# A change to a kernel

A Trainium2 kernel in raw Bass. Each change is traced through the code before it is run; then its result is given, and at the end why.

## The inputs

From the reference program:

~~~python
D_MODEL = 1024
BATCH = 1
SEQ = 256
DEPTH = 4
N_MIXERS = 3
D_FF = 4 * D_MODEL
Q_BLOCK = 128
ROPE_BASE = 10000.0
EPS = 1e-6
NEG_INF = -1e30
MLA_HEADS = 8
MLA_Q_RANK = 256
MLA_KV_RANK = 128
MLA_NOPE = 128
MLA_ROPE = 64
MLA_V = 128
SB_HEADS = 16
SB_HEAD_DIM = D_MODEL // SB_HEADS
RET_HEADS = 4
RET_KEY_DIM = D_MODEL // RET_HEADS
RET_VAL_DIM = 2 * D_MODEL // RET_HEADS
RET_CHUNK = 128
N_MLA_LAYERS = (DEPTH + 2) // 3
N_SB_LAYERS = (DEPTH + 1) // 3
N_RET_LAYERS = DEPTH // 3
DEPTH_2 = 2
GRID_W = 64
CTX_LEN = 256
HEAD_DIM = 128
FNET_GROUPS = 4
FNET_GROUP_DIM = 64
FNET_WIDTH = FNET_GROUPS * FNET_GROUP_DIM
GQA_Q_HEADS = 6
GQA_KV_HEADS = 2
GQA_GROUP = GQA_Q_HEADS // GQA_KV_HEADS
AB_IN_WIDTH = FNET_WIDTH + (GQA_Q_HEADS + 2 * GQA_KV_HEADS) * HEAD_DIM
AB_OUT_WIDTH = FNET_WIDTH + GQA_Q_HEADS * HEAD_DIM
ROPE_THETA = 10000.0
NA_HEADS = 8
NA_WIDTH = NA_HEADS * HEAD_DIM
NA_KH = 8
NA_KW = 16
NA_ROWS_PER_BLOCK = Q_BLOCK // GRID_W
NEG_INF_2 = -1e30
def setup_inputs(seed=0):
    out = dict(first_inputs(seed))
    for name, value in second_inputs(seed + 1).items():
        if name != "x":
            out[name + "_2"] = value
    return out
def setup_inputs(seed=0):
    import zlib
    import numpy as np
    out = dict(_drawn_inputs(seed))
    spreads = {}
    factors = {'mla_q_norm': 4.48,
     'ret_gn_g': 3.344,
     'ctx_2': 3.941,
     'b_mod_2': 2.79,
     'ab_q_norm_2': 8.0,
     'ab_k_norm_2': 8.0,
     'na_rpb_2': 8.0}
    for name, (base, spread) in spreads.items():
        noise = np.random.default_rng([zlib.crc32(name.encode()), seed]).standard_normal(out[name].shape)
        drawn = base * np.exp(spread * noise) if base else spread * noise
        out[name] = __import__('jax').numpy.asarray(drawn.astype(out[name].dtype))
    for name, factor in factors.items():
        out[name] = (out[name] * factor).astype(out[name].dtype)
    return out
~~~

## The kernel

This version passes the check below. Parts that the changes do not touch are left out, as marked.

~~~python
from contextlib import ExitStack
import numpy as np
import concourse.bass as bass
import concourse.mybir as mybir
P = 128
D = 1024
DC = D // P
T = 256
TC = 512
FF = 4096
DEPTH, DEPTH_2 = 4, 2
MODS = 6 * DC
EPS = 1e-6
NEG = -1e30
MLA_H, MLA_NOPE, MLA_ROPE, MLA_V = 8, 128, 64, 128
SB_H, SB_D = 16, 64
# ... lines 17 to 19 left out
EXPERTS, TOP_K, EXP_D, ROUTE_SCALE = 64, 8, 256, 2.5
DN_ALPHA = (2 * DEPTH_2) ** 0.25
BANKS = 8
SLOTS = 8
PIECE = 2048
# ... lines 25 to 40 left out
class Phase:
    def __init__(self, banks, pieces, turns=1, fills=None):
        self.banks, self.pieces, self.turns, self.fills = banks, pieces, turns, fills or turns
    def fill(self, k, turn=0):
        b = self.banks[k]
        return b, self.base[b] + self.banks[:k].count(b) + 1 + self.banks.count(b) * turn
    def piece(self, j, turn=0):
        p = self.first + j
        return p % SLOTS, p // SLOTS + 1 + (self.pieces // SLOTS) * turn, p
# ... lines 50 to 68 left out
def plan():
    order = {}
# ... lines 71 to 100 left out
    for l in range(DEPTH_2):
# ... lines 102 to 106 left out
        else:
            order["na_in", l] = Phase([0, 1, 2, 3] + [4, 5, 6, 7, 0, 1, 2, 3] + [4, 5, 6, 7] * 2, 12)
# ... lines 109 to 118 stand in the diff
            order["moe_turn", l] = Phase(list(range(8)), 0)
# ... lines 120 to 124 left out
    base, first = [0] * BANKS, 0
    for ph in order.values():
        ph.base, ph.first = list(base), first
# ... lines 128 to 132 left out
def mod_plan():
# ... lines 134 to 138 left out
    piece = step = add = 0
    done, out = {}, {}
# ... lines 141 to 144 left out
        first = {}
# ... lines 146 to 157 left out
        add += sum(adds) * n_turns
# ... lines 159 to 165 stand in the diff
class Passes(Phase):
# ... lines 167 to 169 left out
    def fill(self, k, turn=0):
        b = self.banks[k]
        return b, self.base[b] + self.nth[k, turn]
def summed_order(n):
    order = [(SLOT, k) for k in range(4)] + [(ROWS_T + half, k) for k in range(2) for half in range(2)] + [(HIDDEN, 0)]
# ... lines 175 to 178 left out
    def __init__(self, ranks, first=0):
        self.ranks, self.first = ranks, first
# ... lines 181 to 190 left out
        self.order, last = [], {}
        for k, part in steps:
# ... lines 193 to 196 left out
        self.last = last
# ... lines 198 to 203 left out
    first = three_for_two(0) + pair(32) + pair(34) + three_for_two(2) + pair(36) + pair(38)
# ... lines 205 to 216 left out
    rows, caps = (TC, T)[l], MOE[l].cap
# ... lines 218 to 220 left out
        for (low, used), blocks in best.items():
# ... lines 222 to 230 left out
MOE = moe_rounds()
MOD_PLAN, MOD_PIECES = mod_plan()
PLAN, PIECES = plan()
# ... lines 234 to 240 left out
def build(nc, stream, mod_stream, vec_d, tab_d, x_d, ctx_d, pos_d, out_d, h2_d, ff_d):
    ctx = ExitStack()
    with ctx:
# ... lines 244 to 248 left out
        X = sb("X", [P, DC, TC])
        H = sb("H", [P, DC, TC])
# ... lines 251 to 256 left out
        zeros = sb("zeros", [P, TC])
        stat = sb("stat", [P, 4, TC])
        mod = sb("mod", [P, DEPTH, MODS])
        gains = sb("gains", [P, DEPTH, 4, DC])
        mod2 = sb("mod2", [P, DEPTH_2, MODS, 2])
        scale2 = sb("scale2", [P, DEPTH_2, 2, DC, 2])
        cond = sb("cond", [P, DC, 3])
        att_stat = sb("att_stat", [P, 3, UNITS])
        route_s = sb("route_s", [P, 32])
# ... lines 266 to 272 left out
        ps = ctx.enter_context(nc.psum_tensor("ps", [P, BANKS, TC], F32))
        def V(name, i=0, n=1):
            a = VEC[name][0] + i
            return vec[:, a:a + n]
        ident, ones_d, rot = tab[:, 0:P], tab[:, P:2 * P], tab[:, 2 * P:3 * P]
# ... lines 278 to 282 left out
        MU, STD, RSTD = stat[:, 0, :], stat[:, 1, :], stat[:, 2, :]
        def region(at, *shape):
            n = int(np.prod(shape))
            v = arena[:, at:at + n]
            if len(shape) == 2:
                v = v.rearrange("p (a b) -> p a b", a=shape[0])
            elif len(shape) == 3:
                v = v.rearrange("p (a b c) -> p a b c", a=shape[0], b=shape[1])
            return v
        piece_full = [sem(f"piece_full{s}") for s in range(SLOTS)]
        piece_used = [sem(f"piece_used{s}") for s in range(SLOTS)]
        filled = [sem(f"filled{b}") for b in range(BANKS)]
        drained = [sem(f"drained{b}") for b in range(BANKS)]
# ... lines 296 to 307 left out
        mod_first_full = [sem(f"mod_first_full{i}") for i in range(4)]
# ... lines 309 to 319 left out
        x_added = sem("x_added")
# ... lines 321 to 340 left out
        hm_dve = sem("hm_dve")
# ... lines 342 to 346 left out
        ln_scaled = sem("ln_scaled")
        ln_ready = sem("ln_ready")
# ... lines 349 to 359 left out
        h2_stored = sem("h2_stored")
        ff_set = sem("ff_set")
# ... lines 362 to 373 left out
        def wait_filled(eng, ph, k, turn=0):
            b, n = ph.fill(k, turn)
            eng.wait_ge(filled[b], n)
            return b
        def wait_drained(eng, ph, k, turn=0):
            b, n = ph.fill(k, turn)
            eng.wait_ge(drained[b], n)
        def chained(eng, done):
            count = [0]
            def link(ins):
                count[0] += 1
                ins.then_inc(done, 1)
                eng.wait_ge(done, count[0])
# ... lines 387 to 409 left out
        mod_w, mod_first, mod_mla = region(9216, 2, 4, TC), region(0, 8, 4, TC), YS[:, :].rearrange("p (h c n) -> p h c n", h=2, c=4)
        mod_out_at = (1024, 3072, 6144, 10752, 12800, 1024)
# ... lines 412 to 418 stand in the diff
        o_twice, o_key, o_rest = (region(10880 + EXPERTS * i, EXPERTS) for i in range(3))
        o_expert, o_caps = region(6912, EXPERTS), region(6912 + EXPERTS, EXPERTS)
        o_mine, o_place = route_s[:, 24:25], route_s[:, 25:26]
        e_x, e_xt, e_g, e_h = region(7936, 2, D), region(9984, 2, DC, P), region(12032, 2, EXP_D), region(12544, 2, EXP_D)
# ... lines 423 to 435 left out
        def slot(ph, j, turn=0):
# ... lines 437 to 524 left out
        def _(sp):
# ... lines 526 to 537 left out
            for n in range(6):
                if n >= 2:
                    sp.wait_ge(mod_step, MOD_PLAN["mla", 0]["step"] + 4 * (n - 1))
                mods(("mla", 0), n // 2, n % 2)
            sp.dma_start(X[:, :, T:TC], ctx_d).then_inc(ctx_loaded, 16)
# ... lines 543 to 548 stand in the diff
                for j, (r, part) in enumerate(MOE[l].order):
                    p = first + j
                    e = sp.value_load(expert_order[0:1, r:r + 1], min_val=0, max_val=EXPERTS - 1)
                    sp.wait_ge(piece_used[p % SLOTS], p // SLOTS)
# ... lines 553 to 556 left out
            with sp.Fori(1, whole) as i:
                for s in range(SLOTS):
                    sp.wait_ge(piece_used[s], i)
                    sp.dma_start(ring[:, s, :], stream[bass.ds(i * SLOTS + s, 1)].rearrange("a p n -> p (a n)"))\
                        .then_inc(piece_full[s], 16)
            at = whole * SLOTS
# ... lines 563 to 568 stand in the diff
            sp.wait_ge(stored, 16)
            for s in range(SLOTS):
                sp.wait_ge(piece_full[s], 16 * ((PIECES - s + SLOTS - 1) // SLOTS))
        @block.tensor
        def _(pe):
            mm = nc.tensor.matmul
            def take(ph, j, turn=0):
                s, n, p = ph.piece(j, turn)
                pe.wait_ge(piece_full[s], n * 16)
                return ring[:, s, :], None if p == 0 and isinstance(turn, int) and turn == 0 else piece_used[(p - 1) % SLOTS]
            def bank(ph, k, turn=0):
                b, n = ph.fill(k, turn)
                if not isinstance(n, int) or n > 1:
                    pe.wait_ge(drained[b], n - 1)
                return ps[:, b, :], filled[b]
            def products(out, pairs, filled_sem=None, used=None, waits=None):
                for i, (lhs, rhs) in enumerate(pairs):
                    if waits:
                        waits(i)
                    m = mm(out, lhs, rhs, start=(i == 0), stop=(i == len(pairs) - 1))
                    if i == 0 and used is not None:
                        m.then_inc(used, 1)
                if filled_sem is not None:
                    m.then_inc(filled_sem, 1)
# ... lines 593 to 658 left out
            def keep_warm(b, count=7):
                for _ in range(count):
                    mm(ps[:, b, 0:T], ones_d, zeros[:, 0:T], start=True, stop=True)
# ... lines 662 to 903 left out
            def wait_latent(n):
                return lambda c: pe.wait_ge(hm_dve, 8 * n + c + 1)
            def wait_context(n):
                return lambda c: pe.wait_ge(hm_pool, 8 * n + c + 1)
# ... lines 908 to 991 left out
            def layer_norm(m, cols, y, ks):
# ... lines 993 to 999 left out
                for c in range(DC):
                    pe.wait_ge(ln_sq, 8 * m + c + 1)
# ... lines 1002 to 1027 stand in the diff
                    for d in range(nb):
                        mm(out[:, d * EXPERTS:nb * EXPERTS], ones if d else tri,
                           e_sel[:, 0:nb - d, :].rearrange("p a e -> p (a e)"), start=(d == 0), stop=(d == nb - 1))
                    products(out[:, nb * EXPERTS:(nb + 1) * EXPERTS], [(ones, e_sel[:, tb, :]) for tb in range(nb)], full)
                def routing_turned():
                    wait_drained(pe, head, 2 * nb + RANKED)
                    out, full = bank(head, 2 * nb + TURNED)
                    for tb in range(nb):
                        m = nc.tensor.transpose(out[:, tb * P:(tb + 1) * P], by_expert[:, tb, :], ident)
                    m.then_inc(full, 1)
                def in_order():
                    pe.wait_ge(placed, l + 1)
                    out, full = bank(head, 2 * nb + SORTED)
# ... lines 1041 to 1069 stand in the diff
                    if k >= len(rounds):
# ... lines 1071 to 1076 left out
                def rows_turned(k, half):
                    if k >= len(rounds):
                        return
                    pe.wait_ge(gathered[k % 2], 16 * ((before + k) // 2 + 1))
                    out, full = bank(ph, ROWS_T + half, k)
                    for c in range(4):
                        at = (4 * half + c) * P
                        m = nc.tensor.transpose(out[:, c * P:(c + 1) * P], e_x[:, k % 2, at:at + P], ident)
                    m.then_inc(full, 1)
                def weights(k, part):
                    views = []
                    for r in rounds[k].ranks:
                        p = ph.first + plan_.order.index((r, part))
# ... lines 1090 to 1096 stand in the diff
                def used_up(k, part, r, m):
# ... lines 1098 to 1142 left out
                def summed_rows(k, half):
# ... lines 1144 to 1150 left out
                    for tb in range(nb):
                        m = mm(ps[:, 2 * tb + half, :], t_spread[:, k % 2, tb * P:(tb + 1) * P], e_y[:, k % 2, half * 512:(half + 1) * 512],
                               start=False, stop=(k == len(rounds) - 1))
                        if k == len(rounds) - 1:
# ... lines 1155 to 1195 stand in the diff
                        gate_up(k + 1)
# ... lines 1197 to 1269 left out
        def _(act):
# ... lines 1271 to 1279 left out
            def drain(ph, k, out, in_, func=ACT.Copy, turn=0, **kw):
                b, _ = ph.fill(k, turn)
                wait_filled(act, ph, k, turn)
                return fn(out, in_(ps[:, b, :]), func, **kw).then_inc(drained[b], 1)
# ... lines 1284 to 1444 left out
            def neighbours():
# ... lines 1446 to 1448 left out
                for k in range(4, 12, 2):
                    drain(ph, k, n_k[:, k - 4, :], whole)
# ... lines 1451 to 1453 left out
            def moe(l):
# ... lines 1455 to 1470 stand in the diff
                        drain(ph, ROWS_T, e_xt[:, k % 2, 0:4, :], lambda b: b.rearrange("p (c t) -> p c t", c=4), turn=k)
                def silu(k):
# ... lines 1473 to 1492 stand in the diff
                n_spare = spares(act, l)
# ... lines 1494 to 1531 left out
        def _(dve):
# ... lines 1533 to 1535 left out
            MUL, ADD, SUB = ALU.mult, ALU.add, ALU.subtract
            def pairs(b):
                return b.rearrange("p (a t) -> p a t", a=2)
            def drain(ph, k, out, shape=None, turn=0):
                b = wait_filled(dve, ph, k, turn)
                src = ps[:, b, :] if shape is None else shape(ps[:, b, :])
                v.tensor_copy(out, src).then_inc(drained[b], 1)
# ... lines 1543 to 1597 left out
                def rows(i):
                    b = wait_filled(dve, ph, 2 * i)
                    if i >= 2:
                        wait_filled(dve, ph, 2 * i - 3)
                    v.tensor_copy(mod_acc_mla[i % 2], ps[:, b, :]).then_inc(drained[b], 1)
# ... lines 1603 to 1829 left out
            def ffn(l):
# ... lines 1831 to 1837 left out
                def body(turn):
# ... lines 1839 to 1841 left out
                    for j in range(8):
# ... lines 1843 to 1848 left out
                                .then_inc(hidden_ready, 1)
# ... lines 1850 to 1864 stand in the diff
                    b = wait_filled(dve, y, c)
                    dve.wait_ge(x_alpha, 8 * m + c + 1)
                    for n in range(cols // T):
                        at, gate = slice(n * T, (n + 1) * T), mod2[:, l, (3 * i + 2) * DC + c, n:n + 1]
                        last = stt(X[:, c, at], ps[:, b, at], gate, X[:, c, at], MUL, ADD)
                    last.then_inc(drained[b], 1)
                ph = PLAN["ln", m]
                wait_drained(dve, ph, 0)
                for c in range(0, DC, 2):
# ... lines 1874 to 1882 stand in the diff
                    return a_q[:, c, :] if c < GQ_H else a_k[:, c - GQ_H, :]
                for c in range(6):
                    drain(ph, 2 + c, head(c))
# ... lines 1886 to 1903 left out
            def neighbours():
# ... lines 1905 to 1910 left out
                for j in range(3):
                    s, n, _ = PLAN["att", 5].piece(j)
                    dve.wait_ge(piece_full[s], 16 * n)
                attention(5, head_scale)
# ... lines 1915 to 1933 stand in the diff
                link(stt(o_key, ps[:, b, nb * EXPERTS:(nb + 1) * EXPERTS], float(EXPERTS), count1[:, 0:EXPERTS], MUL, SUB))
                link(stt(o_rest, o_key, 1.0, o_twice, MUL, MUL, accum_out=o_mine))
                stt(by_expert[:, 0:nb, EXPERTS:2 * EXPERTS], ps[:, b, 0:nb * EXPERTS].rearrange("p (a e) -> p a e", a=nb), 1.0,
                    e_sel[:, 0:nb, :], ADD, MUL).then_inc(drained[b], 1)
# ... lines 1938 to 1982 left out
            def moe(l):
# ... lines 1984 to 2018 left out
                def rows_turned(k):
                    if k < len(rounds):
                        b = wait_filled(dve, ph, ROWS_T + 1, k)
                        v.tensor_copy(e_xt[:, k % 2, 4:8, :], ps[:, b, :].rearrange("p (c t) -> p c t", c=4)).then_inc(drained[b], 1)
                def gated(k):
                    if k >= len(rounds):
                        return
# ... lines 2026 to 2041 stand in the diff
# ... lines 2042 to 2052 left out
                    for n in range(3):
                        last = ts(pieces_[:, n:n + 1], expert, float(3 * P), float((first + n) * P), MUL, ADD)
                    then(last)
                    ts(spare_int[:, 4 * b:4 * b + 3], pieces_, V("slot", 0), None, ADD).then_inc(spare["picked"][l], 1)
                    assert count[0] == steps, (count[0], steps)
                for b in range(2):
# ... lines 2059 to 2070 stand in the diff
                        .then_inc(spread_ready, 1)
# ... lines 2072 to 2152 left out
            for l in range(DEPTH):
# ... lines 2154 to 2159 left out
                ffn(l)
# ... lines 2161 to 2170 stand in the diff
        def _(pool):
            link = chained(pool, pool_step)
            g = nc.gpsimd
            MUL, ADD, SUB = ALU.mult, ALU.add, ALU.subtract
# ... lines 2175 to 2257 left out
            def scale_residual(n):
                cols = TC if n < 2 else T
                if n < 3:
                    pool.wait_ge(hm_pool, 8 * n + 8)
                for c in range(DC):
                    pool.wait_ge(hm_dve, 8 * n + c + 1)
                    g.tensor_scalar(X[:, c, 0:cols], X[:, c, 0:cols], DN_ALPHA, None, MUL).then_inc(x_alpha, 1)
            def layer_norm(m, cols):
# ... lines 2266 to 2293 stand in the diff
                pool.wait_ge(h2_stored, 48 * (l + 1))
                rounds, before = MOE[l].rounds, rounds_before(l)
                last_pair = max(k for k, rd in enumerate(rounds) if rd.pair)
                def gather(k):
# ... lines 2298 to 2304 left out
                    pool.indirect_dma_start(e_x[:, k % 2, :], None, h2[0:cols], bass.IndirectOffsetOnAxis(slot_token[:, at:at + 1], 0),
                                            bounds_check=cols - 1, oob_is_err=False)\
# ... lines 2307 to 2320 stand in the diff
                    if not isinstance(i, int):
                        pool.wait_ge(spare["output"][l], i - 1)
                    pool.sem_inc(rows_moved, 1)
                    for n in range(3):
# ... lines 2325 to 2336 stand in the diff
                        if k == last_pair + 1:
# ... lines 2338 to 2370 left out
                for tb in range(nb):
                    pool.dma_start(e_acc[:, tb, :], ff[tb * P:(tb + 1) * P]).then_inc(ff_loaded[tb], 16)
            def zero_lane():
# ... lines 2374 to 2380 stand in the diff
                    mla(l)
# ... lines 2382 to 2392 left out
            for l in range(DEPTH_2):
                cols = TC if l == 0 else T
                if l:
                    modulate_context(2 * l)
# ... lines 2397 to 2406 stand in the diff
    return np.asarray(a).reshape(-1, P).T
def chunked(w):
    w = np.asarray(w)
    return w.reshape(-1, P, w.shape[1]).transpose(1, 0, 2)
# ... lines 2411 to 2413 left out
def shape_constants():
# ... lines 2415 to 2423 left out
    before = (k < q).astype(f64)
# ... lines 2425 to 2458 left out
    return dict(tab=tab.astype(f), slot=slot.astype(f), inv_freq=inv_freq.astype(f), parity=parity.astype(f), mla_mask=mla_mask.astype(f),
# ... lines 2460 to 2473 stand in the diff
    for l in range(DEPTH):
# ... lines 2475 to 2497 left out
    for l in range(DEPTH_2):
# ... lines 2499 to 2506 left out
        else:
# ... lines 2508 to 2511 left out
            yield con["window"]
# ... lines 2513 to 2518 stand in the diff
        for turn in range(m["turns"]):
# ... lines 2520 to 2524 left out
def kernel(**inputs):
    import concourse.bacc as bacc
# ... lines 2527 to 2538 stand in the diff
    conds = np.stack([columns(inp["c"][0]), columns(inp["c_2"][0]), columns(inp["c_ctx_2"])], 2)
    ln = [inp[k][l] for l in range(DEPTH_2) for k in ("ln1_g_2", "ln1_b_2", "ln2_g_2", "ln2_b_2")]
# ... lines 2541 to 2564 left out
~~~

## The check

Each version is built for the chip and then run in the instruction-level simulator with its race detector on. The run must end, and the outputs must be finite and agree with the reference within bounds. A version can fail by a data race, a semaphore race, a deadlock, NaN or inf, wrong values, a read of memory that it has not written, or a refusal by the build. The simulator fills memory that was never written with NaN and refuses most reads of bytes that still belong to an earlier tile.

## Change 1, to the kernel above

~~~diff
--- before.py
+++ after.py
@@ -109,10 +109,9 @@
             order["att", 5] = Phase(attention_banks(2 * NA_H), 3)
             order["out2", l] = Phase(list(range(8)), 4)
         order["ln", 2 * l] = Phase([6, 7], 0)
-        order["route", l] = Phase([0], 1)
+        order["route", l] = Phase([0, 2], 1)
         nb = (TC, T)[l] // P
-        order["moe_head", l] = Phase([1, 6, 7, 1, 6, 7, 1, 6][:2 * nb] + [2, 3, 4, 5] + [0, 1, 7, 6]
-                                     + ([0, 1, 3, 4, 5, 6, 7, 0] if l == 0 else []), 3)
+        order["moe_head", l] = Phase([1, 6, 7, 1, 6, 7, 1, 6][:2 * nb] + [0, 1, 7, 2] + [3, 5, 4, 6] + ([5] * 8 if l == 0 else []), 0)
         n = len(MOE[l].rounds)
         if l == 0:
             order["moe", l] = Phase([0, 1, 2, 3, 4, 6, 7], 3 * EXPERTS, fills=n)
@@ -159,7 +158,8 @@
     assert all(n == 12 for n in done.values())
     return out, piece
 ROWS_T, SLOT, HIDDEN_T, HIDDEN, OUTPUT = 0, 2, 3, 4, 5
-RANKED, TURNED, SORTED, PERMUTED, SHARED = 4, 5, 6, 7, 8
+RANKED, TURNED, SORTED, PERMUTED, SHARED_UP, SHARED = 0, 1, 2, 3, 4, 8
+SHARED_PIECES = 3 * DEPTH_2
 FAR = 4 * TC
 RECORDS = 8
 LANE_B = TC + P
@@ -412,7 +412,9 @@
         mod_acc, mod_acc_mla = region(13312, 2, 2, TC), [stat[:, 0, :], stat[:, 3, :]]
         mod_sum = route_s[:, 0:8].rearrange("p (n t) -> p n t", n=2)
         e_acc, sh_g, sh_h = region(0, 4, D), region(4096, 2, TC), region(5120, 2, TC)
-        e_sc, e_sb, e_rep, e_sel, e_w = (region(6144 + 256 * i, 4, EXPERTS) for i in range(5))
+        e_sb, e_rep, e_sel, e_w = (region(6400 + 256 * i, 4, EXPERTS) for i in range(4))
+        e_scores = region(11072, TC)
+        shared_w, shared_full = [region(0, PIECE), region(PIECE, PIECE), stat[:, :, :].rearrange("p a t -> p (a t)")], mod_first_full[0:3]
         by_expert, by_rank = region(7424, 4, 2 * EXPERTS), region(6144, 4, 2 * EXPERTS)
         wts, rank = by_rank[:, :, 0:EXPERTS], by_rank[:, :, EXPERTS:2 * EXPERTS]
         o_turned, o_perm, o_spread = region(9984, 4, P), region(10496, P), region(10624, 2, P)
@@ -543,6 +545,12 @@
             def fixed(p):
                 sp.wait_ge(piece_used[p % SLOTS], p // SLOTS)
                 sp.dma_start(ring[:, p % SLOTS, :], stream[p]).then_inc(piece_full[p % SLOTS], 16)
+            def shared(l):
+                wait_filled(sp, PLAN["ln", 2 * l], 0)
+                for i in range(3):
+                    if i == 2:
+                        sp.wait_ge(ln_scaled, 8 * 2 * l + DC)
+                    sp.dma_start(shared_w[i], stream[PIECES + 3 * l + i]).then_inc(shared_full[i], 16)
             def experts(l):
                 first = PLAN["moe", l].first
                 sp.wait_ge(ordered, l + 1)
@@ -563,6 +571,7 @@
             for l in range(DEPTH_2):
                 for p in range(at, PLAN["moe", l].first):
                     fixed(p)
+                shared(l)
                 at = experts(l)
             sp.wait_ge(ln_ready, 4 * DC)
             sp.dma_start(out_d, X[:, :, 0:T]).then_inc(stored, 16)
@@ -1002,26 +1011,39 @@
                     i = mm(out[:, 0:cols], ones_d, SQ2[:, c, 0:cols], start=(c == 0), stop=(c == DC - 1))
                 i.then_inc(full, 1)
                 if m < 3:
-                    keep_warm(5, (22, 22, 14)[m])
+                    keep_warm(5, (18, 18, 11)[m])
             def moe(l):
                 nb = 4 - 2 * l
                 cols = nb * P
                 n = 2 * l + 1
                 ph = PLAN["route", l]
+                head = PLAN["moe_head", l]
                 w, used = take(ph, 0)
                 out, full = bank(ph, 0)
-                for tb in range(nb):
-                    products(out[:, tb * EXPERTS:(tb + 1) * EXPERTS],
-                             [(H[:, c, tb * P:(tb + 1) * P], w[:, c * EXPERTS:(c + 1) * EXPERTS]) for c in range(DC)],
-                             full if tb == nb - 1 else None, used if tb == 0 else None,
-                             {0: wait_latent(2 * l + 1), 2: wait_context(2 * l + 1)}.get(tb))
-                head = PLAN["moe_head", l]
-                for i in range(2 * nb):
+                for c in range(DC):
+                    wait_latent(n)(c)
+                    if l == 0:
+                        wait_context(n)(c)
+                    m = mm(out[0:EXPERTS, 0:cols], w[:, c * EXPERTS:(c + 1) * EXPERTS], H[:, c, 0:cols], start=(c == 0), stop=(c == DC - 1))
+                    if c == 0:
+                        m.then_inc(used, 1)
+                m.then_inc(full, 1)
+                def rows(i):
                     out, full = bank(head, i)
                     for c in range(4):
                         m = nc.tensor.transpose(out[:, c * P:(c + 1) * P],
                                                 H[:, 4 * (i % 2) + c, (i // 2) * P:(i // 2 + 1) * P], ident)
                     m.then_inc(full, 1)
+                rows(0)
+                rows(1)
+                wait_drained(pe, ph, 0)
+                out, full = bank(ph, 1)
+                for tb in range(nb):
+                    m = nc.tensor.transpose(out[:, tb * EXPERTS:(tb + 1) * EXPERTS], e_scores[0:EXPERTS, tb * P:(tb + 1) * P],
+                                            ident[0:EXPERTS, 0:EXPERTS])
+                m.then_inc(full, 1)
+                for i in range(2, 2 * nb):
+                    rows(i)
                 def ranks():
                     pe.wait_ge(chosen, l + 1)
                     out, full = bank(head, 2 * nb + RANKED)
@@ -1041,29 +1063,39 @@
                     for i in range(2):
                         m = mm(out[:, i * EXPERTS:(i + 1) * EXPERTS], o_spread[:, i, :], o_perm[:, 0:EXPERTS], start=True, stop=True)
                     m.then_inc(full, 1)
+                def permuted():
                     wait_drained(pe, head, 2 * nb + TURNED)
                     out, full = bank(head, 2 * nb + PERMUTED)
                     for tb in range(nb):
                         m = mm(out[:, tb * P:(tb + 1) * P], o_turned[:, tb, :], o_perm, start=True, stop=True)
                     m.then_inc(full, 1)
-                for part in range(2):
-                    w, used = take(head, part)
-                    for q in range(4):
-                        b, _ = head.fill(2 * nb + q)
-                        if part == 0:
-                            bank(head, 2 * nb + q)
-                        for c in range(4):
-                            m = mm(ps[:, b, 0:cols], w[:, c * TC + q * P:c * TC + (q + 1) * P], H[:, 4 * part + c, 0:cols],
-                                   start=(part == c == 0), stop=(part == 1 and c == 3))
-                            if q == c == 0:
-                                m.then_inc(used, 1)
-                        if part == 1:
+                def shared_up(first, end):
+                    for i in range(first, end):
+                        part, q, c = i // 16, i // 4 % 4, i % 4
+                        b, _ = head.fill(2 * nb + SHARED_UP + q)
+                        if part == c == 0:
+                            bank(head, 2 * nb + SHARED_UP + q)
+                        if q == c == 0:
+                            pe.wait_ge(shared_full[part], 32 + 16 * (l + 1))
+                        m = mm(ps[:, b, 0:cols], shared_w[part][:, c * TC + q * P:c * TC + (q + 1) * P], H[:, 4 * part + c, 0:cols],
+                               start=(part == c == 0), stop=(part == 1 and c == 3))
+                        if i == 0:
+                            m.then_inc(piece_used[PLAN["route", l].piece(0)[0]], 1)
+                        if part == 1 and c == 3:
                             m.then_inc(filled[b], 1)
-                        if part == 0 and q == l:
-                            ranks()
-                    if part == 0:
-                        routing_turned()
-                        in_order()
+                def shared_down(i):
+                    if i == 0:
+                        pe.wait_ge(shared_full[2], 32 + 16 * (l + 1))
+                        for q in range(2):
+                            wait_drained(pe, head, 2 * nb + SHARED_UP + 2 + q)
+                    tb, at = i // 2, (i % 2) * 512
+                    if l == 0:
+                        out, full = bank(head, 2 * nb + SHARED + i)
+                        products(out, [(sh_h[:, c, tb * P:(tb + 1) * P], shared_w[2][:, c * D + at:c * D + at + 512]) for c in range(2)], full)
+                    else:
+                        out, _ = bank(PLAN["moe_sum", l], i)
+                        for c in range(2):
+                            mm(out, sh_h[:, c, tb * P:(tb + 1) * P], shared_w[2][:, c * D + at:c * D + at + 512], start=(c == 0), stop=False)
                 ph, plan_ = PLAN["moe", l], MOE[l]
                 rounds, before = plan_.rounds, rounds_before(l)
                 def slots(k):
@@ -1090,7 +1122,7 @@
                         pe.wait_ge(piece_full[p % SLOTS], 16 * (p // SLOTS + 1))
                         views.append(ring[:, p % SLOTS, :])
                     return views
-                done = [piece_used[(ph.first - 1) % SLOTS]]
+                done = []
                 def freeing(m):
                     if done:
                         m.then_inc(done.pop(0), 1)
@@ -1155,41 +1187,46 @@
                             m.then_inc(filled[2 * tb + half], 1)
                     if half and k < len(rounds) - 1:
                         m.then_inc(summed, 1)
+                ranks()
+                shared_up(0, 2 + 2 * l)
+                routing_turned()
+                in_order()
+                shared_up(2 + 2 * l, 3 + 2 * l)
+                permuted()
+                shared_up(3 + 2 * l, 9 + 4 * l)
                 for k in range(4):
                     slots(k)
-                w, used = take(head, 2)
-                for q in range(2):
-                    wait_drained(pe, head, 2 * nb + 2 + q)
+                    if k < 3:
+                        shared_up(9 + 4 * l + 2 * k, 11 + 4 * l + 2 * k)
+                shared_up(15 + 4 * l, 20 + 12 * l)
+                if l:
+                    shared_down(0)
+                    shared_down(1)
+                rows_turned(0, 0)
+                rows_turned(0, 1)
+                gate_up(0)
+                rows_turned(1, 0)
+                rows_turned(1, 1)
                 if l == 0:
-                    for i in range(2 * nb):
-                        out, full = bank(head, 2 * nb + SHARED + i)
-                        tb, at = i // 2, (i % 2) * 512
-                        products(out, [(sh_h[:, c, tb * P:(tb + 1) * P], w[:, c * D + at:c * D + at + 512]) for c in range(2)],
-                                 full, None if i else used)
-                    for k in range(2):
-                        rows_turned(k, 0)
-                        rows_turned(k, 1)
-                    gate_up(0)
+                    shared_up(20, 32)
+                    def beside(k, i):
+                        if k < 2:
+                            shared_down(4 * k + i)
                     for k in range(len(rounds)):
                         rows_turned(k + 2, 0)
                         rows_turned(k + 2, 1)
                         slots(k + 4)
                         hidden_turned(k)
+                        beside(k, 0)
                         gate_up(k + 1)
+                        beside(k, 1)
                         down(k, 0)
+                        beside(k, 2)
                         down(k, 1)
+                        beside(k, 3)
                 else:
-                    for i in range(2 * nb):
-                        out, _ = bank(PLAN["moe_sum", l], i)
-                        tb, at = i // 2, (i % 2) * 512
-                        for c in range(2):
-                            m = mm(out, sh_h[:, c, tb * P:(tb + 1) * P], w[:, c * D + at:c * D + at + 512], start=(c == 0), stop=False)
-                            if i == c == 0:
-                                m.then_inc(used, 1)
-                    for k in range(2):
-                        rows_turned(k, 0)
-                        rows_turned(k, 1)
-                    gate_up(0)
+                    shared_down(2)
+                    shared_down(3)
                     for k in range(len(rounds)):
                         hidden_turned(k)
                         rows_turned(k + 2, 0)
@@ -1455,16 +1492,17 @@
                 nb = 4 - 2 * l
                 cols = nb * P
                 b = wait_filled(act, PLAN["route", l], 0)
-                fn(e_sc[:, 0:nb, :], ps[:, b, 0:nb * EXPERTS].rearrange("p (a e) -> p a e", a=nb), ACT.Sigmoid)\
-                    .then_inc(drained[b], 1)
+                fn(e_scores[0:EXPERTS, 0:cols], ps[0:EXPERTS, b, 0:cols], ACT.Sigmoid).then_inc(drained[b], 1)
                 head, ph = PLAN["moe_head", l], PLAN["moe", l]
                 for i in range(2 * nb):
                     drain(head, i, h2_rows[:, i // 2, (i % 2) * 512:(i % 2 + 1) * 512], whole)
                 drain(head, 2 * nb + TURNED, o_turned[:, 0:nb, :], lambda b: b[:, 0:cols].rearrange("p (a t) -> p a t", a=nb))
-                for i in range(2):
-                    drain(head, 2 * nb + i, sh_g[:, i, 0:cols], lambda b: b[:, 0:cols], ACT.Silu)
-                for i in range(2 * nb if l == 0 else 0):
-                    drain(head, 2 * nb + SHARED + i, e_acc[:, i // 2, (i % 2) * 512:(i % 2 + 1) * 512], whole)
+                def shared_gate(i):
+                    drain(head, 2 * nb + SHARED_UP + i, sh_g[:, i, 0:cols], lambda b: b[:, 0:cols], ACT.Silu)
+                def shared_rows(k, i):
+                    if l == 0 and k < 2:
+                        n = 4 * k + i
+                        drain(head, 2 * nb + SHARED + n, e_acc[:, n // 2, (n % 2) * 512:(n % 2 + 1) * 512], whole)
                 rounds, before = MOE[l].rounds, rounds_before(l)
                 def rows_turned(k):
                     if k < len(rounds):
@@ -1473,20 +1511,29 @@
                     if k < len(rounds):
                         b = wait_filled(act, ph, HIDDEN, k)
                         fn(e_g[:, k % 2, :], ps[:, b, 0:EXP_D], ACT.Silu).then_inc(expert_silu, 1)
+                shared_gate(0)
+                if l:
+                    shared_gate(1)
                 rows_turned(0)
+                silu(0)
                 rows_turned(1)
-                silu(0)
+                if l == 0:
+                    shared_gate(1)
                 for k in range(len(rounds)):
                     if l == 0:
                         rows_turned(k + 2)
                     drain(ph, HIDDEN_T, e_ht, lambda b: b[:, 0:EXP_D].rearrange("p (c t) -> p c t", c=2), turn=k)
                     if l:
                         rows_turned(k + 2)
+                    shared_rows(k, 0)
                     silu(k + 1)
+                    shared_rows(k, 1)
                     if l == 0:
                         wait_drained(act, ph, SLOT, k)
                         wait_past(act, scattered, 16 * (k - 1))
                         drain(ph, OUTPUT, e_y[:, k % 2, 0:512], whole, turn=k, scale=slot_rec[:, k % RECORDS, 1:2])
+                        shared_rows(k, 2)
+                        shared_rows(k, 3)
                     else:
                         wait_past(act, summed, k - 1)
                         drain(ph, OUTPUT, e_y[:, k % 2, 0:512], whole, turn=k)
@@ -1850,15 +1897,12 @@
                         for i in up_done(l, j):
                             mod_block(ph, up_fill(l, j) + 1, ("up", l), i, turn)
                 turns(dve, ph, body, True)
-            def modulate(n):
+            def modulate(n, c):
                 l, i = n // 2, n % 2
-                if n == 0:
-                    dve.wait_ge(x_added, 8 * 2 * DEPTH)
-                for c in range(DC):
-                    shift = 3 * i * DC + c
-                    if n:
-                        dve.wait_ge(ln_ready, 8 * (n - 1) + c + 1)
-                    ts(H[:, c, 0:T], X[:, c, 0:T], scale2[:, l, i, c, 0:1], mod2[:, l, shift, 0:1], MUL, ADD).then_inc(hm_dve, 1)
+                shift = 3 * i * DC + c
+                if n:
+                    dve.wait_ge(ln_ready, 8 * (n - 1) + c + 1)
+                ts(H[:, c, 0:T], X[:, c, 0:T], scale2[:, l, i, c, 0:1], mod2[:, l, shift, 0:1], MUL, ADD).then_inc(hm_dve, 1)
             def layer_norm(m, cols, y):
                 l, i = m // 2, m % 2
                 for c in range(DC):
@@ -1874,9 +1918,12 @@
                     tt(X[:, c, 0:cols], X[:, c, 0:cols], MU[:, 0:cols], SUB).then_inc(xc_dve, 1)
                 wait_drained(dve, ph, 1)
                 link(v.reciprocal(RSTD[:, 0:cols], STD[:, 0:cols]))
-                for c in range(DC):
-                    stt(X[:, c, 0:cols], X[:, c, 0:cols], V("ln", (4 * l + 2 * i) * DC + c), RSTD[:, 0:cols], MUL, MUL)\
-                        .then_inc(ln_scaled, 1)
+                for c in range(DC + 2):
+                    if c < DC:
+                        stt(X[:, c, 0:cols], X[:, c, 0:cols], V("ln", (4 * l + 2 * i) * DC + c), RSTD[:, 0:cols], MUL, MUL)\
+                            .then_inc(ln_scaled, 1)
+                    if c >= 2 and m < 3:
+                        modulate(m + 1, c - 2)
             def fourier_gqa():
                 ph = PLAN["ab_in", 0]
                 def head(c):
@@ -1915,19 +1962,21 @@
             def route(l, nb):
                 tt(o_twice, ident[:, 0:EXPERTS], ident[:, EXPERTS:2 * EXPERTS], ADD)
                 ts(o_spread[:, 1, :], ones, V("slot", 0), None, MUL)
-                wait_drained(dve, PLAN["route", l], 0)
+                b = wait_filled(dve, PLAN["route", l], 1)
+                scores = ps[:, b, 0:nb * EXPERTS].rearrange("p (a e) -> p a e", a=nb)
                 for tb in range(nb):
-                    sc, biased, rest, top = e_sc[:, tb, :], e_sb[:, tb, :], e_rep[:, tb, :], route_s[:, 0:8]
+                    sc, biased, rest, top = scores[:, tb, :], e_sb[:, tb, :], e_rep[:, tb, :], route_s[:, 0:8]
                     link(tt(biased, sc, V("e_bias", l * EXPERTS, EXPERTS), ADD))
                     link(v.max(top, biased))
                     link(v.match_replace(rest, top, biased, NEG))
                 tt(e_sel[:, 0:nb, :], e_rep[:, 0:nb, :], e_sb[:, 0:nb, :], ALU.is_lt).then_inc(chosen, 1)
                 dve.wait_ge(chosen, l + 1)
                 for tb in range(nb):
-                    link(stt(e_w[:, tb, :], e_sc[:, tb, :], 1.0, e_sel[:, tb, :], MUL, MUL, accum_out=route_s[:, 8 + tb:9 + tb]))
+                    link(stt(e_w[:, tb, :], scores[:, tb, :], 1.0, e_sel[:, tb, :], MUL, MUL, accum_out=route_s[:, 8 + tb:9 + tb]))
                 link(v.reciprocal(route_s[:, 16:16 + nb], route_s[:, 8:8 + nb]))
                 for tb in range(nb):
-                    ts(by_expert[:, tb, 0:EXPERTS], e_w[:, tb, :], route_s[:, 16 + tb:17 + tb], ROUTE_SCALE, MUL, MUL)
+                    last = ts(by_expert[:, tb, 0:EXPERTS], e_w[:, tb, :], route_s[:, 16 + tb:17 + tb], ROUTE_SCALE, MUL, MUL)
+                last.then_inc(drained[b], 1)
             def sort_experts(l, nb):
                 head = PLAN["moe_head", l]
                 b = wait_filled(dve, head, 2 * nb + RANKED)
@@ -2026,16 +2075,19 @@
                     dve.wait_ge(expert_silu, before + k + 1)
                     b = wait_filled(dve, ph, HIDDEN, k)
                     tt(e_h[:, k % 2, :], e_g[:, k % 2, :], ps[:, b, EXP_D:2 * EXP_D], MUL).then_inc(drained[b], 1)
+                def shared_hidden(i):
+                    wait_drained(dve, head, 2 * nb + SHARED_UP + i)
+                    b = wait_filled(dve, head, 2 * nb + SHARED_UP + 2 + i)
+                    tt(sh_h[:, i, 0:cols], sh_g[:, i, 0:cols], ps[:, b, 0:cols], MUL).then_inc(drained[b], 1)
                 one_hot(0)
                 one_hot(1)
-                for i in range(2):
-                    wait_drained(dve, head, 2 * nb + i)
-                    b = wait_filled(dve, head, 2 * nb + 2 + i)
-                    tt(sh_h[:, i, 0:cols], sh_g[:, i, 0:cols], ps[:, b, 0:cols], MUL).then_inc(drained[b], 1)
                 for k in range(4):
                     records(k)
                     if k < 3:
                         one_hot(k + 2)
+                if l:
+                    for i in range(2):
+                        shared_hidden(i)
                 count_spares(l, nb)
                 n_spare = spares(dve, l)
                 def spare_pick(i, b):
@@ -2059,12 +2111,17 @@
                     with dve.If(n_spare > b):
                         spare_pick(b, b)
                 rows_turned(0)
+                if l == 0:
+                    gated(0)
                 rows_turned(1)
+                if l == 0:
+                    for i in range(2):
+                        shared_hidden(i)
                 if l:
                     for i in range(2):
                         last = ts(t_number[:, i * P:(i + 1) * P], count1, float(i * P - 1 - FAR), None, ADD)
                     link(last)
-                gated(0)
+                    gated(0)
                 def spread(k):
                     wait_past(dve, summed, k - 1)
                     ts(t_spread[:, k % 2, :], t_number, slot_rec[:, k % RECORDS, 0:1], slot_rec[:, k % RECORDS, 1:2], ALU.is_equal, MUL)\
@@ -2161,10 +2218,12 @@
                 post_norm(2 * l + 1, PLAN["ffn_down", l])
             for l in range(DEPTH_2):
                 cols = TC if l == 0 else T
-                modulate(2 * l)
+                if l == 0:
+                    dve.wait_ge(x_added, 8 * 2 * DEPTH)
+                    for c in range(DC):
+                        modulate(0, c)
                 (fourier_gqa, neighbours)[l]()
                 layer_norm(2 * l, cols, PLAN["out2", l])
-                modulate(2 * l + 1)
                 moe(l)
                 layer_norm(2 * l + 1, cols, PLAN["moe_turn", l])
         @block.gpsimd
@@ -2266,28 +2325,32 @@
                 wait_drained(pool, PLAN["ln", m], 0)
                 for c in range(1, DC, 2):
                     g.tensor_tensor(X[:, c, 0:cols], X[:, c, 0:cols], MU[:, 0:cols], SUB).then_inc(xc_pool, 1)
+                if m % 2 == 0:
+                    link(g.memset(e_x, 0.0))
             def fourier_gqa():
                 for c in range(8):
                     wait_drained(pool, PLAN["ab_in", 0], 20 + c)
                     q = a_q[:, c, 0:T] if c < GQ_H else a_k[:, c - GQ_H, 0:T]
                     link(g.tensor_tensor(q, q, ax_cos, MUL))
                     g.tensor_tensor(q, q, a_t[:, c % 2, :], ADD).then_inc(ab_roped, 1)
-            def moe(l):
+            def before_moe(l):
                 nb = 4 - 2 * l
                 cols = nb * P
-                head, ph = PLAN["moe_head", l], PLAN["moe", l]
-                h2, ff = h2_d[l], ff_d
                 vals = slot_vals[:, :, :].rearrange("p a (e v) -> p a e v", v=6)
                 link(g.memset(vals[:, 0:nb, :, 0], 1.0))
                 link(g.tensor_scalar(vals[:, 0:nb, :, 0], vals[:, 0:nb, :, 0], V("slot", 0), None, MUL))
                 for tb in range(nb):
                     link(g.memset(vals[:, tb, :, 1], float(tb * P - FAR)))
                 g.memset(vals[:, 0:nb, :, 2], 0.0).then_inc(slot_consts, 1)
-                link(g.memset(e_x, 0.0))
                 for half in range(2):
-                    pool.dma_start(h2[cols:cols + P, half * 512:(half + 1) * 512], zeros[:, 0:512]).then_inc(h2_stored, 16)
+                    pool.dma_start(h2_d[l][cols:cols + P, half * 512:(half + 1) * 512], zeros[:, 0:512]).then_inc(h2_stored, 16)
                     if l == 0:
-                        pool.dma_start(ff[cols:cols + P, half * 512:(half + 1) * 512], zeros[:, 0:512]).then_inc(ff_set, 16)
+                        pool.dma_start(ff_d[cols:cols + P, half * 512:(half + 1) * 512], zeros[:, 0:512]).then_inc(ff_set, 16)
+            def moe(l):
+                nb = 4 - 2 * l
+                cols = nb * P
+                head, ph = PLAN["moe_head", l], PLAN["moe", l]
+                h2, ff = h2_d[l], ff_d
                 for i in range(2 * nb):
                     wait_drained(pool, head, i)
                 pool.dma_start(h2[0:cols].rearrange("(a p) n -> p a n", p=P), h2_rows[:, 0:nb, :]).then_inc(h2_stored, 16)
@@ -2307,14 +2370,11 @@
                         .then_inc(gathered[k % 2], 16)
                 gather(0)
                 gather(1)
-                if l == 0:
-                    for i in range(2 * nb):
-                        wait_drained(pool, head, 2 * nb + SHARED + i)
-                    pool.dma_start(ff[0:cols].rearrange("(a p) n -> p a n", p=P), e_acc[:, 0:nb, :]).then_inc(ff_set, 16)
+                scale_residual(2 * l + 1)
                 gather(2)
                 gather(3)
                 if l == 0:
-                    pool.wait_ge(ff_set, 16 * (8 + 3))
+                    pool.wait_ge(ff_set, 16 * (8 + 2))
                 n_spare = spares(pool, l)
                 def spare_pick(i, b):
                     pool.wait_ge(spare["picked"][l], i + 1)
@@ -2325,12 +2385,22 @@
                         pool.indirect_dma_start(sp_w[b][n], None, stream.rearrange("s p n -> (s p) n"),
                                                 bass.IndirectOffsetOnAxis(spare_int[:, 4 * b + n:4 * b + n + 1], 0))\
                             .then_inc(spare[f"weights{b}"][l], 16)
-                for b in range(2):
-                    with pool.If(n_spare > b):
-                        spare_pick(b, b)
+                def first_picks():
+                    for b in range(2):
+                        with pool.If(n_spare > b):
+                            spare_pick(b, b)
+                if l:
+                    wait_filled(pool, ph, HIDDEN_T, 0)
+                    first_picks()
                 for k in range(len(rounds)):
                     gather(k + 4)
                     if l == 0:
+                        if k == 2:
+                            for i in range(2 * nb):
+                                wait_drained(pool, head, 2 * nb + SHARED + i)
+                            pool.dma_start(ff[LANE_B:LANE_B + cols].rearrange("(a p) n -> p a n", p=P), e_acc[:, 0:nb, :]).then_inc(ff_set, 16)
+                            pool.wait_ge(ff_set, 16 * (8 + 3))
+                            first_picks()
                         for half in range(2):
                             wait_drained(pool, ph, OUTPUT + half, k)
                         wait_past(pool, scattered, 16 * k)
@@ -2374,7 +2444,7 @@
                 pool.wait_ge(zeros_set, 1)
                 for tb in range(TC // P):
                     for half in range(2):
-                        pool.dma_start(ff_d[LANE_B + tb * P:LANE_B + (tb + 1) * P, half * 512:(half + 1) * 512], zeros[:, 0:512])\
+                        pool.dma_start(ff_d[tb * P:(tb + 1) * P, half * 512:(half + 1) * 512], zeros[:, 0:512])\
                             .then_inc(ff_set, 16)
             for l in range(DEPTH):
                 if l % 3 == 0:
@@ -2397,10 +2467,10 @@
                 scale_residual(2 * l)
                 if l == 0:
                     fourier_gqa()
+                before_moe(l)
                 layer_norm(2 * l, cols)
                 if l == 0:
                     modulate_context(2 * l + 1)
-                scale_residual(2 * l + 1)
                 moe(l)
                 layer_norm(2 * l + 1, cols)
 def columns(a):
@@ -2460,14 +2530,12 @@
                 sb=sb.astype(f), decay=np.concatenate(decay, 1).astype(f), dft=dft.astype(f),
                 window=chunked(window.astype(f)).reshape(P, -1), dr=dr, dc=dc)
 def pieces_of(inp, con):
+    def gate_up(g, u):
+        both = np.concatenate([chunked(g), chunked(u)], 2)
+        yield both[:, 0:4].reshape(P, -1)
+        yield both[:, 4:8].reshape(P, -1)
     def experts(l):
         gate, up, down = (inp[n][l] for n in ("moe_w_gate_2", "moe_w_up_2", "moe_w_down_2"))
-        def gate_up(g, u):
-            both = np.concatenate([chunked(g), chunked(u)], 2)
-            yield both[:, 0:4].reshape(P, -1)
-            yield both[:, 4:8].reshape(P, -1)
-        yield from gate_up(inp["sh_w_gate_2"][l], inp["sh_w_up_2"][l])
-        yield chunked(inp["sh_w_down_2"][l]).reshape(P, -1)
         for e in range(EXPERTS):
             yield from gate_up(gate[e], up[e])
             yield chunked(down[e]).reshape(P, -1)
@@ -2513,6 +2581,9 @@
             yield from by_columns(inp["na_w_out_2"][0], 256)
         yield chunked(inp["moe_w_router_2"][l]).reshape(P, -1)
         yield from experts(l)
+    for l in range(DEPTH_2):
+        yield from gate_up(inp["sh_w_gate_2"][l], inp["sh_w_up_2"][l])
+        yield chunked(inp["sh_w_down_2"][l]).reshape(P, -1)
 def mod_pieces_of(inp):
     tables = {"mod": inp["ada_w"], "mod2": inp["w_mod_2"]}
     for m in MOD_PLAN.values():
@@ -2527,12 +2598,12 @@
     from concourse.bass_utils import run_bass_kernel_spmd
     inp = {k: np.asarray(a) for k, a in inputs.items()}
     con = shape_constants()
-    stream = np.zeros((PIECES, P, PIECE), np.float32)
+    stream = np.zeros((PIECES + SHARED_PIECES, P, PIECE), np.float32)
     n = 0
     for piece in pieces_of(inp, con):
         stream[n, :, 0:piece.shape[1]] = piece
         n += 1
-    assert n == PIECES, (n, PIECES)
+    assert n == len(stream), (n, PIECES)
     mod_stream = np.stack(list(mod_pieces_of(inp)))
     assert len(mod_stream) == MOD_PIECES
     vec = np.zeros((P, NVEC), np.float32)
~~~

### Trace

1. The diff in order.
- `plan()`: route banks [0] -> [0, 2]; `moe_head` gets a new bank list and 0 pieces.
- Constants: RANKED..PERMUTED are renumbered; SHARED_UP and SHARED_PIECES are new.
- Regions: `e_sc` goes, `e_scores` is region(11072, TC). `shared_w` is arena 0..4096 plus `stat`; `shared_full` is `mod_first_full[0:3]`.
- SP: new `shared(l)` between the fixed and the expert pieces.
- PE: shorter keep_warm; router product transposed; row transposes split; shared product cut into `shared_up`/`shared_down`, interleaved with ranking, slots and rounds; `done` starts empty.
- ACT: sigmoid into `e_scores`; `shared_gate` and `shared_rows` placed among the rounds.
- DVE: `modulate` per column inside `layer_norm`; `route` reads scores from PSUM; `shared_hidden` moved, and `gated(0)` moved ahead of it for l = 0.
- Pool: `e_x` memset and constants moved earlier; `scale_residual(2l+1)` moved into `moe`; shared rows stored at LANE_B in round 2; `first_picks` later.
- Host: shared pieces go to the end of `stream`.

2. Pieces. `moe_head` loses 3 pieces per layer, so PIECES falls by 6 and SHARED_PIECES = 6 restores the total. `pieces_of` yields the shared ones last, in the index order `PIECES + 3 * l + i`. The largest index is PIECES+5, inside the array. With zero pieces in ln and moe_head, the piece before `moe.first` is the router's. It is freed by `m.then_inc(piece_used[PLAN["route", l].piece(0)[0]], 1)` at i == 0, which follows the router product on PE. That replaces the old initial entry of `done`, so each slot still gets one increment.

3. `shared_full` expects 32 before layer 0: 48, then 64. `mod_first` holds 8 pieces and there are 4 semaphores, which fits two DMAs of 16 each. The issuing lines are left out. Given 32, each wait needs the full count of every DMA so far, as the Trainium skill's DMA page requires (only the full increment means landed).

4. Does the third piece overwrite live `stat`? It waits for `ln_scaled >= 8 * 2 * l + DC`, i.e. 8 for l = 0 and 24 for l = 1, which is every RSTD reader of norm 2l. MU readers precede those through the centred X. The interleaved `modulate` reads X, scale2 and mod2, not `stat`. The first two pieces wait for the mean fill, which PE issues after the out2 products. Other users of arena 0..4096 at that time are in lines left out.

5. `route` in DVE: one PSUM input per instruction, `sc` from PSUM with `V("e_bias")` from SBUF, and `scores` with `e_sel` from SBUF. That is legal: a VectorE instruction may take at most one tensor from PSUM. The drain increment sits on the last `ts`, after all the linked PSUM reads. The bank 2 refill by PERMUTED waits for `drained[2]` through `bank`. The transposed product is 64 partitions by 512 columns, one bank. The `e_scores` read on PE is ordered by `wait_drained(pe, ph, 0)`.

6. Head bank indices for l = 0, nb = 4, 2nb = 8. The list is 1,6,7,1,6,7,1,6, then k=8..11 -> 0,1,7,2, then k=12..15 (SHARED_UP+q) -> 3,5,4,6, then k=16..23 -> 5. So q0 is bank 3, q1 bank 5, q2 bank 4, q3 bank 6. The moe phase of l = 0 is `Phase([0, 1, 2, 3, 4, 6, 7], ...)`: rows 0 and 1, SLOT bank 2, HIDDEN_T bank 3, HIDDEN bank 4, OUTPUT 6 and 7. Bank 5 is absent from it, so the late SHARED fills on 5 do not collide with rounds. Banks 3, 4 and 6 are shared between `shared_up` and the rounds; the question is whether `shared_up` always finishes there before the round fill.

7. Run PE for l = 0. `shared_up(0,2)`, (2,3), (3,9), (9,11), (11,13), (13,15), (15,20). With part = i//16 and q = i//4%4:
- i = 0..15 is part 0 of q0..q3, opening banks 3, 5, 4, 6;
- i = 16..19 is part 1 of q0, which increments `filled[3]` at i = 19;
- q1 (20..23), q2 (24..27), q3 (28..31) are unfinished.
Then come `rows_turned(0, 0)`, `rows_turned(0, 1)`, `gate_up(0)`, and only after `rows_turned(1, *)` the `shared_up(20, 32)`.

8. `gate_up(0)` produces the HIDDEN fill, turn 0, in bank 4. Let B be the number of bank 4 fills before `moe_head`. The head adds one, k=14, giving n = B+1 for q2. Then `base[4]` for moe is B+1 and HIDDEN turn 0 has n = B+2. `bank` does `pe.wait_ge(drained[b], n - 1)`, so PE waits for `drained[4] >= B+1`, which is q2's own drain.

9. Who drains q2? `shared_hidden(0)` does `b = wait_filled(dve, head, 2 * nb + SHARED_UP + 2 + i)`, k = 14, bank 4, waiting for `filled[4] >= B+1`. That increment is on the matmul at i = 27, inside `shared_up(20, 32)`, behind `gate_up(0)` on the same PE stream. PE waits for DVE and DVE waits for a PE instruction further on. No other engine drains bank 4 for that fill: ACT's `shared_gate` handles q0 and q1, banks 3 and 5.

10. The body of `gate_up` is left out, so does the conclusion depend on it? Test from DVE alone. For l = 0 the order is `rows_turned(0)`, `gated(0)`, `rows_turned(1)`, `shared_hidden(0)`. `gated(0)` waits for `expert_silu`, which follows ACT's `wait_filled(act, ph, HIDDEN, k)`, i.e. `filled[4] >= B+2`. That count contains both q2's fill and the HIDDEN fill. A HIDDEN fill that respects bank 4 cannot come until q2 is drained, and q2 is drained only after `gated(0)` on DVE. The cycle stands in this second form too, even if PE finished `shared_up` first. Only a `gate_up` that ignored the bank's drain could avoid it, and it would then overwrite q2's open partial sum.

11. Is bank 3 what the interleaving would allow? q0 in bank 3 is complete at i = 19 and `shared_gate(0)` drains it before `silu(0)`, but `gate_up(0)` asks for bank 4. Bank 3 is needed first by `hidden_turned(0)`, after `shared_up(20, 32)`. So the early-finished quarter is not in the bank that the first round needs.

12. Layer 1: `shared_up(19, 32)` finishes everything before `gate_up(0)`, and DVE runs `shared_hidden` before `gated(0)`. No such cycle there, but layer 0 comes first.

13. Pool, briefly: `e_x` zeroing is linked and comes before the gathers. The ff regions are swapped consistently between `zero_lane` and the shared-row store: 8 zero DMAs plus 2 give 16*10, then 16*11. `scale_residual(1)` waits on `hm_dve` and `hm_pool`, which the norm and `modulate_context` supply. Its X write has no cycle with the visible waits.

14. Weighing. The storage of shared weights, the semaphore bases and the store order close or rest on unseen lines. The bank 4 cycle in layer 0 is fixed by program order and plan counts and is met on every schedule: PE stands before `gate_up(0)`, ACT in `silu(0)`, DVE in `gated(0)`. No race or wrong value is found before it. The forecast is a deadlock in the first mixture block.

Verdict before the run: it deadlocks (chance of passing: 4 in 100).

### Result

The version deadlocked.

~~~text
DeadlockException: Deadlock detected!
simulate(): machine quiescent with 13 timeline(s) still parked — deadlock:
  Core 0: ACT waits for PE, PE waits for ACT.
  The program has branches, so an instruction said to be still to come may never run.
  Core 0: ACT is stuck at I-20097 (Activation, kernel.py:1513): filled4 (Sem120) is 61 and must be >= 63. PE I-13085 (Matmult, kernel.py:1146) would add 1, but comes 8 instructions after I-13076, where PE is stuck; 93 more instructions would add to it.
  Core 0: PE is stuck at I-13076 (EventSemaphore, just before kernel.py:1146): drained4 (Sem128) is 61 and must be >= 62. ACT I-20706 (Activation, kernel.py:1320) woul
~~~

## Trying a fix

Steps 7 to 11 found it: PE I-13076 awaits `drained4` 62 (at 61) inside `gate_up(0)`, before `shared_up(20, 32)`; ACT awaits `filled4` 63 (at 61) in `silu(0)`. The message is cut. Swapping the banks of q0 and q2 gives HIDDEN the early-drained bank.

~~~diff
--- before.py
+++ after.py
@@ -112,5 +112,5 @@
         order["route", l] = Phase([0, 2], 1)
         nb = (TC, T)[l] // P
-        order["moe_head", l] = Phase([1, 6, 7, 1, 6, 7, 1, 6][:2 * nb] + [0, 1, 7, 2] + [3, 5, 4, 6] + ([5] * 8 if l == 0 else []), 0)
+        order["moe_head", l] = Phase([1, 6, 7, 1, 6, 7, 1, 6][:2 * nb] + [0, 1, 7, 2] + [4, 5, 3, 6] + ([5] * 8 if l == 0 else []), 0)
         n = len(MOE[l].rounds)
         if l == 0:
~~~

q0 ends at i = 19 and `shared_gate(0)` drains bank 4 before `silu(0)`, so `gate_up(0)` can fill it. q2 ends in bank 3 before `hidden_turned(0)`, and DVE reaches `shared_hidden(0)` once `gated(0)` is past. Bank totals stay the same. Later increments of both semaphores follow the counted ones. The risk is a second fault in the rounds, spare picks or regions, which rest partly on left-out lines; it weighs less than the closed cycle. Chance of passing: 77 in 100.

The patched version passed the check.

The pass confirms that exchanging the banks of q0 and q2 clears the deadlock and that the rounds of both layers then run to the end; the patched version was not run on a chip. The cut message names ACT I-20706 as an instruction that would add to `drained4`, but the drain that PE lacks is q2's, and in the printed code that is DVE's `tt` in `shared_hidden(0)`. The patch cures the fault by placement, adds no wait, and gives up no part of the change or its interleaving. Layer 1 takes the same list, although its order had no such cycle. No other printed place needs mending.

## Why change 1 failed

A bank's next fill waits for the drain of its previous fill, so every matmul of that previous fill has to stand earlier on PE. This comes from `pe.wait_ge(drained[b], n - 1)` in `bank` and from program order. Before the change, both parts of the shared gate and up product were issued ahead of `gate_up(0)`. ACT drained the gate quarters ahead of `silu(0)`, and DVE drained the up quarters ahead of `gated(0)`. The rule is in the code's counts and program order, so a chip would hang too (not run).

The trace in hindsight. Steps 7 to 9 decided it, step 10 added the second circle through DVE, and step 11 pointed to the repair. Step 10's doubt about the left-out body of `gate_up` is settled, since PE is parked on bank 4's drain. Step 3 rested on left-out issuing lines for the base of 32, and step 4 left other users of the arena open. The patched version keeps those lines and passes, which settles them for the simulator only. The trace named no second fault, and the run showed none.

To carry over. When a product is split so that part of it is issued after another phase's first fill, list which banks are still open at the split. Check that every fill issued before the rest of the product uses only banks whose earlier fill already has all its matmuls earlier in PE's order. Check also, for every fill, that the drain of the bank's earlier fill does not stand behind a wait that needs the new fill, directly or through another engine.
